# Cache-output stores moved to the SP queue, and the pool mixing matmuls alternated over two PSUM banks between the first Z projections

A Trainium2 kernel in raw Bass, reviewed for correctness before it was run.

## The reference

~~~python
import jax, jax.numpy as jnp
from jax import lax
import numpy as np
D_MODEL = 1024
BATCH = 1
SEQ = 256
DEPTH = 1
DEC_BATCH = 8
DEC_SEQ = 4
PAST_LEN = 2048
PAGE_SIZE = 128
POOL_WINDOWS = (2, 4, 8, 16)
POOL_GROUPS = len(POOL_WINDOWS)
POOL_GROUP_DIM = 128
POOL_DIM = POOL_GROUPS * POOL_GROUP_DIM
POOL_BUF = max(POOL_WINDOWS) - 1
N_HEADS = 8
HEAD_DK = 128
HEAD_DV = 128
QK_DIM = N_HEADS * HEAD_DK
V_DIM = N_HEADS * HEAD_DV
CONV_WIDTH = 4
CONV_DIM = 2 * QK_DIM + V_DIM
DELTA_CHUNK = 64
N_GROUPS = 4
EXPERTS_PER_GROUP = 8
N_EXPERTS = N_GROUPS * EXPERTS_PER_GROUP
TOP_K = 2
D_EXPERT = 256
IN_DIM = POOL_DIM + CONV_DIM + 2 * N_HEADS + V_DIM + 2 * D_MODEL
SPLITS = [int(s) for s in np.cumsum([POOL_DIM, CONV_DIM, N_HEADS, N_HEADS, V_DIM, D_MODEL])]
EPS = 1e-6
kernel_name = 'hybrid_pool_gdn_hmoe_step'
def rmsnorm(x, w):
    xf = x.astype(jnp.float32)
    y = xf * lax.rsqrt(jnp.mean(xf * xf, axis=-1, keepdims=True) + EPS)
    return (y * w.astype(jnp.float32)).astype(x.dtype)
def l2norm(x):
    xf = x.astype(jnp.float32)
    return xf * lax.rsqrt(jnp.sum(xf * xf, axis=-1, keepdims=True) + EPS)
def pool_mix(u, buf, pos0, w_pool, pool_scale):
    B, T, _ = u.shape
    ext = jnp.concatenate([buf.astype(u.dtype), u], axis=1)
    cs = jnp.cumsum(ext.astype(jnp.float32), axis=1)
    cs = jnp.pad(cs, ((0, 0), (1, 0), (0, 0)))
    pos = pos0 + jnp.arange(T)
    means = []
    for gi, win in enumerate(POOL_WINDOWS):
        sl = slice(gi * POOL_GROUP_DIM, (gi + 1) * POOL_GROUP_DIM)
        s = cs[:, POOL_BUF + 1:POOL_BUF + 1 + T, sl] - cs[:, POOL_BUF + 1 - win:POOL_BUF + 1 - win + T, sl]
        cnt = jnp.minimum(win, pos + 1).astype(jnp.float32)
        means.append(s / cnt[None, :, None])
    pooled = jnp.stack(means, axis=2) - u.astype(jnp.float32).reshape(B, T, POOL_GROUPS, POOL_GROUP_DIM)
    y = jnp.einsum('btgc,gcd->btgd', pooled.astype(u.dtype), w_pool)
    y = y * pool_scale.reshape(POOL_GROUPS, POOL_GROUP_DIM)
    return y.reshape(B, T, POOL_DIM), ext[:, -POOL_BUF:]
def causal_conv(u, buf, w_conv):
    T = u.shape[1]
    ext = jnp.concatenate([buf.astype(u.dtype), u], axis=1)
    out = ext[:, 0:T] * w_conv[0]
    for j in range(1, CONV_WIDTH):
        out = out + ext[:, j:j + T] * w_conv[j]
    return jax.nn.silu(out), ext[:, -(CONV_WIDTH - 1):]
def gated_delta_chunked(q, k, v, g, beta, s0, chunk):
    B, T, H, DK = q.shape
    DV = v.shape[-1]
    n = T // chunk
    f32 = jnp.float32
    def blocks(a):
        a = a.astype(f32).reshape((B, n, chunk) + a.shape[2:])
        return jnp.moveaxis(a, 2, 3)
    q = blocks(q) * DK ** -0.5
    k = blocks(k)
    v = blocks(v)
    g = blocks(g)
    beta = blocks(beta)
    G = jnp.cumsum(g, axis=-1)
    idx = jnp.arange(chunk)
    causal = idx[:, None] >= idx[None, :]
    strict = idx[:, None] > idx[None, :]
    decay = jnp.exp(jnp.where(causal, G[..., :, None] - G[..., None, :], -jnp.inf))
    kb = k * beta[..., None]
    A = jnp.einsum('bnhid,bnhjd->bnhij', kb, k) * decay * strict
    eye = jnp.eye(chunk, dtype=f32)
    t_inv = lax.linalg.triangular_solve(eye + A, jnp.broadcast_to(eye, A.shape),
                                        left_side=True, lower=True, unit_diagonal=True)
    w = jnp.einsum('bnhij,bnhjd->bnhid', t_inv, kb * jnp.exp(G)[..., None])
    u = jnp.einsum('bnhij,bnhjd->bnhid', t_inv, v * beta[..., None])
    q_dec = q * jnp.exp(G)[..., None]
    a_qk = jnp.einsum('bnhid,bnhjd->bnhij', q, k) * decay
    g_last = G[..., -1]
    k_dec = k * jnp.exp(g_last[..., None] - G)[..., None]
    def step(S, xs):
        w_c, u_c, qd_c, aqk_c, kd_c, gl_c = xs
        v_new = u_c - jnp.einsum('bhcd,bhde->bhce', w_c, S)
        o_c = jnp.einsum('bhcd,bhde->bhce', qd_c, S) + jnp.einsum('bhij,bhje->bhie', aqk_c, v_new)
        S = S * jnp.exp(gl_c)[..., None, None] + jnp.einsum('bhcd,bhce->bhde', kd_c, v_new)
        return S, o_c
    xs = (jnp.moveaxis(w, 1, 0), jnp.moveaxis(u, 1, 0), jnp.moveaxis(q_dec, 1, 0),
          jnp.moveaxis(a_qk, 1, 0), jnp.moveaxis(k_dec, 1, 0), jnp.moveaxis(g_last, 1, 0))
    S, o = lax.scan(step, s0.astype(f32), xs)
    o = jnp.moveaxis(jnp.moveaxis(o, 0, 1), 3, 2).reshape(B, T, H, DV)
    return o, S
def hier_moe(h, w_router_group, b_router_group, w_router_expert, b_router_expert, w_gate, w_up, w_down):
    hf = h.astype(jnp.float32)
    lg = hf @ w_router_group.astype(jnp.float32) + b_router_group.astype(jnp.float32)
    p_group = jax.nn.softmax(lg, axis=-1)
    gsel = jnp.argmax(lg, axis=-1)
    pg = jnp.take_along_axis(p_group, gsel[..., None], axis=-1)
    le = jnp.einsum('btd,dge->btge', hf, w_router_expert.astype(jnp.float32)) + b_router_expert.astype(jnp.float32)
    le_sel = jnp.take_along_axis(le, gsel[..., None, None], axis=2)[..., 0, :]
    top_v, top_i = lax.top_k(le_sel, TOP_K)
    w_k = jax.nn.softmax(top_v, axis=-1) * pg
    expert_id = gsel[..., None] * EXPERTS_PER_GROUP + top_i
    combine = jnp.sum(jax.nn.one_hot(expert_id, N_EXPERTS, dtype=jnp.float32) * w_k[..., None], axis=-2)
    a = jnp.einsum('btd,edf->btef', h, w_gate)
    b = jnp.einsum('btd,edf->btef', h, w_up)
    act = jax.nn.silu(a) * b * combine[..., None].astype(h.dtype)
    return jnp.einsum('btef,efd->btd', act, w_down)
def trunk_layer(x, pool_buf, conv_buf, s0, pos0, chunk, norm1_w, w_in, w_pool, pool_scale, w_conv, a_log,
                dt_bias, o_norm_w, w_branch_pool, w_branch_delta, w_out, norm2_w, w_router_group,
                b_router_group, w_router_expert, b_router_expert, w_gate, w_up, w_down):
    B, T, _ = x.shape
    f32 = jnp.float32
    h = rmsnorm(x, norm1_w)
    proj = jnp.einsum('btd,de->bte', h, w_in)
    u_pool, u_qkv, b_raw, a_raw, z, gate_pool, gate_delta = jnp.split(proj, SPLITS, axis=-1)
    y_pool, pool_buf_new = pool_mix(u_pool, pool_buf, pos0, w_pool, pool_scale)
    qkv, conv_buf_new = causal_conv(u_qkv, conv_buf, w_conv)
    q, k, v = jnp.split(qkv, [QK_DIM, 2 * QK_DIM], axis=-1)
    q = l2norm(q.reshape(B, T, N_HEADS, HEAD_DK))
    k = l2norm(k.reshape(B, T, N_HEADS, HEAD_DK))
    v = v.reshape(B, T, N_HEADS, HEAD_DV)
    beta = jax.nn.sigmoid(b_raw.astype(f32))
    g = -jnp.exp(a_log.astype(f32)) * jax.nn.softplus(a_raw.astype(f32) + dt_bias.astype(f32))
    o, s_new = gated_delta_chunked(q, k, v, g, beta, s0, chunk)
    o = rmsnorm(o, o_norm_w) * jax.nn.silu(z.reshape(B, T, N_HEADS, HEAD_DV).astype(f32))
    y_delta = o.reshape(B, T, V_DIM).astype(x.dtype)
    branch_pool = jnp.einsum('btc,cd->btd', y_pool, w_branch_pool)
    branch_delta = jnp.einsum('btc,cd->btd', y_delta, w_branch_delta)
    merged = jax.nn.sigmoid(gate_pool) * branch_pool + jax.nn.sigmoid(gate_delta) * branch_delta
    x = x + jnp.einsum('btd,de->bte', merged, w_out)
    x = x + hier_moe(rmsnorm(x, norm2_w), w_router_group, b_router_group, w_router_expert,
                     b_router_expert, w_gate, w_up, w_down)
    return x, pool_buf_new, conv_buf_new, s_new.astype(x.dtype)
def setup_inputs(seed: int = 0) -> dict:
    key = jax.random.key(seed)
    ks = jax.random.split(key, 28)
    f32 = jnp.float32
    L = DEPTH
    def nrm(k, shape, scale):
        return jax.random.normal(k, shape, f32) * scale
    dt = jax.random.uniform(ks[11], (L, N_HEADS), f32, 0.001, 0.1)
    return {
        'x_prompt': nrm(ks[0], (BATCH, SEQ, D_MODEL), 1.0),
        'x_sample': nrm(ks[1], (DEC_BATCH, DEC_SEQ, D_MODEL), 1.0),
        'cache_pool': nrm(ks[2], (L, DEC_BATCH, POOL_BUF, POOL_DIM), 1.0),
        'cache_conv': nrm(ks[3], (L, DEC_BATCH, CONV_WIDTH - 1, CONV_DIM), 1.0),
        'state_delta': nrm(ks[4], (L, DEC_BATCH, N_HEADS, HEAD_DK, HEAD_DV), 0.3),
        'norm1_w': 1.0 + nrm(ks[5], (L, D_MODEL), 0.02),
        'w_in': nrm(ks[6], (L, D_MODEL, IN_DIM), D_MODEL ** -0.5),
        'w_pool': nrm(ks[7], (L, POOL_GROUPS, POOL_GROUP_DIM, POOL_GROUP_DIM), POOL_GROUP_DIM ** -0.5),
        'pool_scale': 1.0 + nrm(ks[8], (L, POOL_DIM), 0.1),
        'w_conv': nrm(ks[9], (L, CONV_WIDTH, CONV_DIM), CONV_WIDTH ** -0.5),
        'a_log': jnp.log(jax.random.uniform(ks[10], (L, N_HEADS), f32, 1.0, 16.0)),
        'dt_bias': jnp.log(jnp.expm1(dt)),
        'o_norm_w': 1.0 + nrm(ks[12], (L, HEAD_DV), 0.02),
        'w_branch_pool': nrm(ks[13], (L, POOL_DIM, D_MODEL), POOL_DIM ** -0.5),
        'w_branch_delta': nrm(ks[14], (L, V_DIM, D_MODEL), V_DIM ** -0.5),
        'w_out': nrm(ks[15], (L, D_MODEL, D_MODEL), D_MODEL ** -0.5),
        'norm2_w': 1.0 + nrm(ks[16], (L, D_MODEL), 0.02),
        'w_router_group': nrm(ks[17], (L, D_MODEL, N_GROUPS), D_MODEL ** -0.5),
        'b_router_group': nrm(ks[18], (L, N_GROUPS), 0.01),
        'w_router_expert': nrm(ks[19], (L, D_MODEL, N_GROUPS, EXPERTS_PER_GROUP), D_MODEL ** -0.5),
        'b_router_expert': nrm(ks[20], (L, N_GROUPS, EXPERTS_PER_GROUP), 0.01),
        'w_gate': nrm(ks[21], (L, N_EXPERTS, D_MODEL, D_EXPERT), D_MODEL ** -0.5),
        'w_up': nrm(ks[22], (L, N_EXPERTS, D_MODEL, D_EXPERT), D_MODEL ** -0.5),
        'w_down': nrm(ks[23], (L, N_EXPERTS, D_EXPERT, D_MODEL), D_EXPERT ** -0.5),
        'final_norm_w': 1.0 + nrm(ks[24], (D_MODEL,), 0.02),
    }
def reference(x_prompt, x_sample, cache_pool, cache_conv, state_delta, norm1_w, w_in, w_pool, pool_scale,
              w_conv, a_log, dt_bias, o_norm_w, w_branch_pool, w_branch_delta, w_out, norm2_w,
              w_router_group, b_router_group, w_router_expert, b_router_expert, w_gate, w_up, w_down,
              final_norm_w):
    B, T = x_prompt.shape[0], x_prompt.shape[1]
    dt = x_prompt.dtype
    xp, xs = x_prompt, x_sample
    pool_p, conv_p, delta_p, pool_s, conv_s, delta_s = [], [], [], [], [], []
    for layer in range(DEPTH):
        lp = (norm1_w[layer], w_in[layer], w_pool[layer], pool_scale[layer], w_conv[layer], a_log[layer],
              dt_bias[layer], o_norm_w[layer], w_branch_pool[layer], w_branch_delta[layer], w_out[layer],
              norm2_w[layer], w_router_group[layer], b_router_group[layer], w_router_expert[layer],
              b_router_expert[layer], w_gate[layer], w_up[layer], w_down[layer])
        xp, pb, cb, sb = trunk_layer(
            xp, jnp.zeros((B, POOL_BUF, POOL_DIM), dt), jnp.zeros((B, CONV_WIDTH - 1, CONV_DIM), dt),
            jnp.zeros((B, N_HEADS, HEAD_DK, HEAD_DV), jnp.float32), 0, min(DELTA_CHUNK, T), *lp)
        pool_p.append(pb)
        conv_p.append(cb)
        delta_p.append(sb)
        xs, pb, cb, sb = trunk_layer(
            xs, cache_pool[layer], cache_conv[layer], state_delta[layer], PAST_LEN, xs.shape[1], *lp)
        pool_s.append(pb)
        conv_s.append(cb)
        delta_s.append(sb)
    y_prompt = rmsnorm(xp, final_norm_w)
    y_sample = rmsnorm(xs, final_norm_w)
    return (y_prompt, y_sample, jnp.stack(pool_p), jnp.stack(conv_p), jnp.stack(delta_p),
            jnp.stack(pool_s), jnp.stack(conv_s), jnp.stack(delta_s))
_drawn_inputs = setup_inputs
def setup_inputs(seed=0):
    import zlib
    import numpy as np
    out = dict(_drawn_inputs(seed))
    spreads = {}
    factors = {'b_router_expert': 5.374, 'final_norm_w': 2.856}
    for name, (base, spread) in spreads.items():
        noise = np.random.default_rng([zlib.crc32(name.encode()), seed]).standard_normal(out[name].shape)
        drawn = base * np.exp(spread * noise) if base else spread * noise
        out[name] = __import__('jax').numpy.asarray(drawn.astype(out[name].dtype))
    for name, factor in factors.items():
        out[name] = (out[name] * factor).astype(out[name].dtype)
    return out
~~~

## The kernel before

This version passed the check below.

Parts that the change does not touch are left out, as marked.

~~~python
from contextlib import ExitStack
import concourse.bass as bass
from concourse import mybir
F32 = mybir.dt.float32
I32 = mybir.dt.int32
U32 = mybir.dt.uint32
ALU = mybir.AluOpType
ACT = mybir.ActivationFunctionType
AX = mybir.AxisListType
P = 128
D = 1024
KD = D // P
TP = 256
BD, TD = 8, 4
TS = BD * TD
T = TP + TS
TILES = [P, P, TS]
NT = len(TILES)
H = 8
DK = 128
NG = 4
PBUF = 15
CW = 4
NQKV = 3 * H
POOL_C, QKV_C = 0, NG * P
AB_C = QKV_C + NQKV * P
Z_C = AB_C + 2 * H
GATE_C = Z_C + H * P
NE, NGR, EPG = 32, 4, 8
FE = 256
QE = 4
CAP = P // QE
ROUNDS = -(-T // CAP)
QUADS = NE // QE
MORE_MAX = (ROUNDS - 1) * QUADS // 2
FAR = 1.0e6
NEVER = -1.0e30
LOW = -3.0e38
RW = 8 + NE
EPS = 1e-6
SLOT = 8 * 256
RA = 6
PROJ = ([QKV_C + P * c for c in range(NQKV)] + [POOL_C + P * g for g in range(NG)]
        + [Z_C + P * h for h in range(H)] + [GATE_C + P * m for m in range(2 * KD)])
N_V, N_POOL, N_Z, N_GATE, N_PROJ = 2 * H, NQKV, NQKV + NG, NQKV + NG + H, len(PROJ)
IN_ITEMS = N_PROJ // 2
BP_ITEMS, BD_ITEMS, WO_ITEMS = 2, 4, 4
A_ITEMS = IN_ITEMS + BP_ITEMS + BD_ITEMS + WO_ITEMS
ARENA = 50560
CE = CW - 1 + TP
EW = CE + BD * (CW - 1 + TD)
PE0 = PBUF + TP
EPW = PE0 + BD * (PBUF + TD)
NACC = EW - (CW - 1)
RAWC = CE - (CW - 1)
RAWN = EW - RAWC
LEAD_GATES = 9
Z_AHEAD = 2
LATE_GATES = range(N_GATE + LEAD_GATES, N_PROJ)
TILE, HALF = 32, P // 2
BESIDE = 2
N_MERGE, N_YEV = 10, 5
BP_AT = {2 * d + 2: d for d in range(KD)}
OSQ = [n + 3 for n in range(2 * H)]
SQUARES = 2 * H + 2
SET = 4
UNITS = [(j, half) for j in range(2) for half in range(2)]
UNIT_BANKS = ((6, 7, 2, 5), (6, 7, 5, 3), (6, 7, 5, 4), (6, 7, 2, 5))
UNIT_AT = {0: 0, 1: 1, 2: 2, 5: 3}
DIAG_AT = (N_GATE + 2) // 2 + RA - 1
EVEN_GATES, ODD_GATES = (8, 9, 11, 12), (2, 3, 4, 5)
UPS, DOWNS = (13, 14, 15, 6), (7, 10, 0, 1)
N_SLOTS = 16
WO_STEPS = [(2, None)] + [(t, j) for t in range(2) for j in range(WO_ITEMS)]
LAST_STEP = len(WO_STEPS) - 1
ORDER = (2, 0, 1)
LOGIT_BANK, RANK_BANK = {2: 6, 0: 7, 1: 6}, {2: 6, 0: 7, 1: 7}
ROW_BANK = (5, 6, 7, 2)
PIECES = [(0, 0), (1, 0), (0, 1), (1, 1), (2, None)]
NY = len(PIECES)
PEEL = 2
FIRST_TURNS, TURN = 1 + NT + 2, 1 + 2 + 1 + NT
def hybrid_step(nc, x_prompt, x_sample, cache_pool, cache_conv, state_delta, norm1_w, w_in, w_pool,
                pool_scale, w_conv, a_log, dt_bias, o_norm_w, w_branch_pool, w_branch_delta, w_out,
                norm2_w, w_router_group, b_router_group, w_router_expert, b_router_expert, w_gate,
                w_up, w_down, final_norm_w, y_prompt, y_sample, new_pool_prompt, new_conv_prompt,
                new_delta_prompt, new_pool_sample, new_conv_sample, new_delta_sample):
    x_rows = [x_prompt[0, 0:P, :], x_prompt[0, P:TP, :], x_sample.rearrange("b t d -> (b t) d")]
    y_rows = [y_prompt[0, 0:P, :], y_prompt[0, P:TP, :], y_sample.rearrange("b t d -> (b t) d")]
    def dram(name, shape, dt=F32):
        return nc.dram_tensor(name, shape, dt, kind="Internal").ap()
    def image(name):
        flat = dram(name, (8 * (16 * 2 * H * P + 16),))
        blocks = flat.rearrange("(m r) -> m r", m=8)[:, 0:16 * 2 * H * P]
# ... lines 95 to 98 left out
    with ExitStack() as ctx:
        def sb(name, shape, dt=F32):
            return ctx.enter_context(nc.sbuf_tensor(name, shape, dt))
        def sem(name):
            return ctx.enter_context(nc.semaphore(name))
        ps = [ctx.enter_context(nc.psum_tensor(f"ps{i}", [P, 512], F32)) for i in range(8)]
        arena = sb("arena", [P, ARENA])
        class Cut:
            def __init__(self, at):
                self.at = at
            def take(self, n, parts=P):
                self.at += n
                assert self.at <= ARENA, self.at
                return arena[0:parts, self.at - n:self.at]
        slots = [arena[:, SLOT * i:SLOT * (i + 1)] for i in range(2 * RA)]
        low = Cut(RA * SLOT)
        AT = low.take(2 * H * P).rearrange("p (g i) -> p g i", i=P)
        X = low.take(2 * H * P)
        XT = low.take(2 * H * P).rearrange("p (g i) -> p g i", i=P)
# ... lines 118 to 120 left out
        rbd_room = low.take(4 * H * TS)
        assert low.at <= 2 * RA * SLOT
        conv_raw = arena[0:BD * (CW - 1), RA * SLOT:RA * SLOT + NQKV * P]
        pool_raw = arena[0:BD * PBUF, RA * SLOT + NQKV * P:RA * SLOT + NQKV * P + NG * P]
        pooled = Sd.rearrange("p u b v -> p (u b v)")[:, 0:NG * T].rearrange("p (g t) -> p g t", g=NG)
        St = X[:, 2 * 4 * P:2 * H * P].rearrange("p (h v) -> p h v", h=H)
        high = Cut(2 * RA * SLOT)
        base_b = high.at
        hT = high.take(KD * T).rearrange("p (k t) -> p k t", k=KD)
        merged = hT
        qkvT = high.take(NQKV * T).rearrange("p (c t) -> p c t", c=NQKV)
        zT = high.take(H * T).rearrange("p (c t) -> p c t", c=H)
        gT = high.take(2 * KD * T).rearrange("p (c t) -> p c t", c=2 * KD)
        xt = gT.rearrange("p c t -> p (c t)")[:, 0:NT * D].rearrange("p (n d) -> p n d", n=NT)
        work0 = high.at
        E = [high.take(EW) for _ in range(3)]
        EP = [high.take(EPW) for _ in range(2)]
        C = [high.take(NACC) for _ in range(2)]
        high.take(2 * T)
        sq_room = arena[:, RA * SLOT + 2 * 2 * H * P:RA * SLOT + 4 * 2 * H * P]
        SQ = [sq_room[:, T * j:T * (j + 1)] for j in range(8)]
        ss_rows = sq_room[:, T * 8:T * 9]
# ... lines 143 to 147 left out
        one_of_32 = sq_room[:, T * 9:T * 9 + 4 * 32].rearrange("p (j c) -> p j c", j=4)
        wa = [Sd.rearrange("p u b v -> p (u b v)")[:, NG * T + EPW * j:NG * T + EPW * (j + 1)] for j in range(2)]
        work1 = high.at
        stage = high.take(NQKV * P)
        b_end = high.at
        oTok = hT.rearrange("p k t -> p (k t)")[:, 0:2 * D].rearrange("p (n d) -> p n d", n=2)
        ypT = high.take(NG * T).rearrange("p (g t) -> p g t", g=NG)
        cT = rows_d.rearrange("p r h i -> p (r h i)")[:, 0:NQKV * BD * (CW - 1)].rearrange("p (c r) -> p c r", c=NQKV)
        pcT = rbd_room[:, 0:NG * BD * PBUF].rearrange("p (c r) -> p c r", c=NG)
        RB = high.take(3 * TP).rearrange("p (r t) -> p r t", r=3)
        Dt = high.take(TP)
# ... lines 159 to 195 left out
        R = [rbf[:, 0:P], rbf[:, P:2 * P]]
# ... lines 197 to 221 left out
        NQ = 7
# ... lines 223 to 245 left out
        G = b.take(NT * P).rearrange("p (n s) -> p n s", n=NT)
# ... lines 247 to 275 left out
        place = sb("place", [P, 1])
        homes = [Sd[:, 0], Sd[:, 1], rows_d, rbd_room, late_room[:, 0:BD * P]] + [stage[:, BD * P * i:BD * P * i + BD * P] for i in range(3)]
        state = [v if i < 2 else (v.rearrange("p r h i -> p (r h i)") if i == 2 else v).rearrange("p (b v) -> p b v", b=BD)
                 for i, v in enumerate(homes)]
# ... lines 280 to 300 left out
        S = Sems()
# ... lines 302 to 313 left out
        for n in range(N_PROJ):
            free[n] = (free[n - 1] if n else 0) + (2 if n < N_POOL else 3 if n < N_Z else 1)
        X_IN = {0: S["x_in"], 1: S["x_in1"], 2: S["x_in2"]}
        block = ctx.enter_context(nc.Block())
        @block.sync
        def _(sp):
            for n in ORDER:
                sp.dma_start(xt[0:TILES[n], n, :], x_rows[n]).then_inc(X_IN[n], 16)
            sp.dma_start(wab, w_in[0, :, AB_C:Z_C].rearrange("(k p) n -> p k n", p=P)).then_inc(S["misc_in"], 16)
            def diagonal_blocks():
                sp.wait_ge(S["prep_done"], H)
                sp.dma_start(a_image, AT.rearrange("p g i -> p (g i)")).then_inc(S["diag"], 16)
                sp.wait_ge(S["diag"], 16 * 2)
                for m in range(8):
                    sp.dma_start(And[16 * m:16 * m + 16, :].rearrange("g (j i) -> g j i", i=16),
                                 a_blocks[m].rearrange("j g i -> g j i")).then_inc(S["diag"], 16)
                sp.wait_ge(S["sub_done"], 1)
                for m in range(8):
                    to = x_image[16 * m:16 * m + 16, :].rearrange("i (g c) -> g i c", c=TILE)
                    sp.dma_start(to[:, :, 16 * (m % 2):16 * (m % 2) + 16],
                                 Xd[16 * m:16 * m + 16, :].rearrange("g (i c) -> g i c", i=16)).then_inc(S["diag"], 16)
                sp.wait_ge(S["diag"], 16 * 18)
                sp.wait_ge(S["sd_pe"], 2)
                sp.dma_start(X[:, 0:2 * H * TILE], x_image).then_inc(S["diag"], 16)
            for i in range(A_ITEMS):
                if i >= RA:
                    s, v = item_read(i - RA)
                    sp.wait_ge(s, v)
                to = slots[i % RA]
                if i < IN_ITEMS:
                    c = PROJ[2 * i]
                    src = w_in[0, :, c:c + 256].rearrange("(k p) n -> p k n", p=P)
                elif i < IN_ITEMS + BP_ITEMS:
                    c = 512 * (i - IN_ITEMS)
                    src = w_branch_pool[0, :, c:c + 512].rearrange("(k p) n -> p k n", p=P)
                else:
                    j = i - IN_ITEMS - BP_ITEMS
                    w = w_branch_delta if j < BD_ITEMS else w_out
                    c = 256 * (j % BD_ITEMS)
                    src = w[0, :, c:c + 256].rearrange("(k p) n -> p k n", p=P)
                sp.dma_start(to.rearrange("p (k n) -> p k n", n=src.shape[2]), src).then_inc(ring_in[i % RA], 16)
                if i == RA + 15:
                    sp.wait_ge(S["memsets"], 1)
                    sp.dma_start(x_image, X[:, 0:2 * H * TILE]).then_inc(S["diag"], 16)
                if i == DIAG_AT:
                    diagonal_blocks()
            def part_load(w, table, e, s):
                src = table[0, e] if isinstance(e, int) else table[0, bass.ds(e, 1)].rearrange("e a b -> (e a) b")
                a = src.shape[0] // P
                sp.dma_start(slots[s].rearrange("p (a n) -> p a n", a=a),
                             src.rearrange("(p a) n -> p a n", a=a)).then_inc(ring_in[s], 16)
            def gates(q, first, u):
                sp.wait_ge(S["m_gate"], q - 1)
                for e, s in enumerate(ODD_GATES if u else EVEN_GATES):
                    part_load(q, w_gate, first + e, s)
            def ups_downs(q, first):
                sp.wait_ge(S["m_up"], q)
                for e, s in enumerate(UPS):
                    part_load(q, w_up, first + e, s)
                sp.wait_ge(S["m_dn1"], q)
                for e, s in enumerate(DOWNS):
                    part_load(q, w_down, first + e, s)
            sp.wait_ge(S["y_done"], 6)
            sp.wait_ge(S["sd_out"], 16 * H)
            for e, s in enumerate(EVEN_GATES):
                part_load(0, w_gate, e, s)
            sp.wait_ge(S["bd_dve"], KD)
            for e, s in enumerate(UPS):
                part_load(0, w_up, e, s)
            for e, s in enumerate(DOWNS):
                if s == 7:
                    sp.wait_ge(S["out_dma"], 32)
                if s < RA:
                    held, v = item_read(max(i for i in range(A_ITEMS) if i % RA == s))
                    sp.wait_ge(held, v)
                part_load(0, w_down, e, s)
            for e, s in enumerate(ODD_GATES):
                held, v = item_read(max(i for i in range(A_ITEMS) if i % RA == s))
                sp.wait_ge(held, v)
                part_load(1, w_gate, QE + e, s)
# ... lines 394 to 413 left out
        def _(pool):
# ... lines 415 to 429 left out
            for u in (U4, B4, S4):
                link(nc.gpsimd.memset(u[:, :], 1.0))
                v = u[:, :].rearrange("p (b t) -> p b t", t=TD)
                link(nc.gpsimd.affine_select(out=v, in_=v, compare_op=ALU.is_ge, fill=0.0, base=0,
                                             pattern=[[-TD, BD], [0, TD]], channel_multiplier=1))
                link(nc.gpsimd.affine_select(out=v, in_=v, compare_op=ALU.is_ge, fill=0.0, base=TD - 1,
                                             pattern=[[TD, BD], [0, TD]], channel_multiplier=-1))
            for u, b0 in ((U4, 0), (S4, -1)):
                link(nc.gpsimd.affine_select(out=u[:, :], in_=u[:, :], compare_op=ALU.is_ge, fill=0.0, base=b0,
# ... lines 439 to 488 left out
            nc.gpsimd.memset(X, 0.0).then_inc(S["memsets"], 1)
            pool.wait_ge(S["pool_dve"], NG)
            pool.wait_ge(S["newp_t"], NG)
            link(nc.gpsimd.memset(Xd, 0.0))
            xd = Xd.rearrange("p (i c) -> p i c", i=16)
            nc.gpsimd.affine_select(out=xd, in_=xd, compare_op=ALU.not_equal, fill=1.0, base=0,
                                    pattern=[[1, 16], [-1, 16]], channel_multiplier=0).then_inc(S["memsets"], 1)
            def spread(v, m, n):
                return v.unsqueeze(2).to_broadcast([m, v.shape[1], n])
            pool.wait_ge(S["conv"], NQKV)
            pool.wait_ge(S["wp_pe"], NG)
            def row_masks():
                for i, v in enumerate((g_, brk, rqk[:, :, 0:H])):
# ... lines 502 to 572 left out
        def _(act):
# ... lines 574 to 591 left out
            def x_square(t):
                m = TILES[t]
                act.wait_ge(X_IN[t], 16)
                nc.scalar.activation(stage[0:m, D * t:D * t + D], xt[0:m, t, :], ACT.Square,
                                     accum_out=ss1[0:m, t:t + 1]).then_inc(S["sq_sum"], 1)
            def x_root(t):
# ... lines 598 to 605 left out
            for to, src in ((dtb, dt_bias.partition_broadcast(P).rearrange("p a b -> p (a b)")),
                            (alog, a_log.partition_broadcast(P).rearrange("p a b -> p (a b)")),
                            (wpool, w_pool[0].rearrange("g c d -> c g d")),
                            (wr[:, :, 0:NGR], w_router_group[0].rearrange("(k p) g -> p k g", k=KD)),
                            (wr[:, :, 8:RW], w_router_expert[0].rearrange("(k p) g e -> p k (g e)", k=KD)),
                            (rb_[:, 0:NGR], b_router_group.partition_broadcast(P).rearrange("p a b -> p (a b)")),
                            (rb_[:, 8:RW], b_router_expert.partition_broadcast(P).rearrange("p a b c -> p (a b c)"))):
                act.dma_start(to, src).then_inc(S["misc_in"], 16)
            act.dma_start(new_pool_sample[0, :, 0:PBUF - TD, :], cache_pool[0, :, TD:PBUF, :]).then_inc(S["out_dma"], 16)
            def evac(n):
                act.wait_ge(S["proj"], n + 1)
                src = ps[n % 2]
                if n < NQKV:
                    if n >= 3:
                        act.wait_ge(S["conv"], n - 2)
                        act.wait_ge(S["raw_t"], n - 2)
                    else:
                        act.wait_ge(S["pads"], 1)
                    dst, at, lead, w = E[n % 3], CW - 1, CE, CW - 1
                elif n < N_Z:
                    g = n - NQKV
                    if g >= 2:
                        act.wait_ge(S["pool_dve"], g - 1)
                        act.wait_ge(S["newp_t"], g - 1)
                    dst, at, lead, w = EP[g % 2], PBUF, PE0, PBUF
                if n < N_Z:
                    nc.scalar.activation(dst[:, at:at + TP], src[:, 0:TP], ACT.Copy).then_inc(S["proj_free"], 1)
                    nc.scalar.activation(dst[:, lead:].rearrange("p (b r) -> p b r", b=BD)[:, :, w:],
                                         src[:, TP:T].rearrange("p (b t) -> p b t", b=BD),
                                         ACT.Copy).then_inc(S["proj_free"], 1)
                    if n >= N_POOL:
                        nc.scalar.activation(C[n % 2][:, 0:TS], src[:, TP:T], ACT.Copy).then_inc(S["proj_free"], 1)
                elif n < N_GATE:
                    nc.scalar.activation(zT[:, n - N_Z, :], src[:, 0:T], ACT.Silu).then_inc(S["proj_free"], 1)
                else:
                    nc.scalar.activation(gT[:, n - N_GATE, :], src[:, 0:T], ACT.Tanh, scale=0.5).then_inc(S["proj_free"], 1)
            def silu(n):
                act.wait_ge(S["conv"], n + 1)
                nc.scalar.activation(qkvT[:, n, 0:TP], C[n % 2][:, 0:TP], ACT.Silu).then_inc(S["silu"], 1)
                nc.scalar.activation(qkvT[:, n, TP:T - TD].rearrange("p (b t) -> p b t", t=TD),
                                     C[n % 2][:, CE:CE + 7 * (BD - 1)].rearrange("p (b t) -> p b t", t=7)[:, :, 0:TD],
                                     ACT.Silu).then_inc(S["silu"], 1)
                nc.scalar.activation(qkvT[:, n, T - TD:T], C[n % 2][:, NACC - TD:NACC], ACT.Silu).then_inc(S["silu"], 1)
                if n < N_V:
                    if n >= 8:
                        act.wait_ge(S["ssd"], n // 4 - 1)
                    act.wait_ge(S["silu"], 3 * n + 3)
                    nc.scalar.activation(SQ[n % 8], qkvT[:, n, :], ACT.Square).then_inc(S["sqd"], 1)
            def raw_rows(j):
                act.wait_ge(S["raw_t"], 4 * j + 4)
                nc.scalar.activation(stage[0:RAWN, 512 * j:512 * j + 512], ps[2 + j % 2][0:RAWN, :],
                                     ACT.Copy).then_inc(S["raw_ev"], 1)
            for n in range(NQKV):
                evac(n)
                if n >= 1:
                    silu(n - 1)
                if n == 3:
                    act.wait_ge(S["ab_ev"], 2)
                    nc.scalar.activation(t2, t2, ACT.Exp, scale=-1.0).then_inc(S["soft"], 1)
                    nc.scalar.activation(beta, ab[:, :, 0:H], ACT.Exp, scale=-1.0).then_inc(S["soft"], 1)
                    nc.scalar.activation(alog, alog, ACT.Exp).then_inc(S["soft"], 1)
                    act.wait_ge(S["ab_ev"], 3)
                    nc.scalar.activation(t3, t4, ACT.Ln).then_inc(S["soft"], 1)
                if n == 6:
                    act.wait_ge(S["g_scal"], 1)
                    nc.scalar.activation(t1, Gc, ACT.Exp).then_inc(S["g_exp"], 1)
                    nc.scalar.activation(kds, kds, ACT.Exp).then_inc(S["g_exp"], 1)
                    nc.scalar.activation(eGl, Gl, ACT.Exp).then_inc(S["g_exp"], 1)
                    nc.scalar.activation(eGd, eGd, ACT.Exp).then_inc(S["g_exp"], 1)
                if n % 4 == 1 and n >= 5:
                    raw_rows(n // 4 - 1)
                if n == N_V + 4:
                    act.wait_ge(S["ss_sc"], 2)
                    nc.scalar.activation(rqk, rqk, ACT.Sqrt).then_inc(S["ss_sqrt"], 1)
            silu(NQKV - 1)
            raw_rows(NQKV // 4 - 1)
            act.wait_ge(S["raw_ev"], NQKV // 4)
            act.dma_start(new_conv_prompt[0, 0], stage[0:CW - 1, :]).then_inc(S["stage_out"], 16)
            for b_ in range(BD):
                at = CW - 1 + 7 * b_ + TD
                act.dma_start(new_conv_sample[0, b_], stage[at:at + CW - 1, :]).then_inc(S["stage_out"], 16)
            def rows_exp(h):
                act.wait_ge(S["dt"], h + 1)
                nc.scalar.activation(egq, ps[3 + h % 2][:, P:TP], ACT.Exp).then_inc(S["expd"], 1)
                for c in range(2):
                    v = Dt[:, P * c:P * c + P]
                    nc.scalar.activation(v, v, ACT.Exp, bias=nGc[:, c, h:h + 1]).then_inc(S["expd"], 1)
            def pool_rows(g):
                act.wait_ge(S["wp_pe"], g + 1)
                nc.scalar.activation(ypT[:, g, :], ps[7][:, 0:T], ACT.Copy,
                                     scale=smallT[:, 104 + g:105 + g]).then_inc(S["wp_ev"], 1)
            for n in range(N_POOL, N_Z):
                evac(n)
            act.wait_ge(S["stage_out"], 16 * (1 + BD))
            act.wait_ge(S["newp_t"], NG)
            nc.scalar.activation(stage[0:PBUF, 0:512], ps[2][0:PBUF, :], ACT.Copy).then_inc(S["newp_ev"], 1)
            nc.scalar.activation(stage[0:TS, 512:1024], ps[6][0:TS, :], ACT.Copy).then_inc(S["newp_ev"], 1)
            act.wait_ge(S["newp_ev"], 2)
            act.dma_start(new_pool_prompt[0, 0], stage[0:PBUF, 0:512]).then_inc(S["stage_out"], 16)
            for b_ in range(BD):
                act.dma_start(new_pool_sample[0, b_, PBUF - TD:PBUF, :],
                              stage[TD * b_:TD * b_ + TD, 512:1024]).then_inc(S["stage_out"], 16)
            for n in range(Z_AHEAD):
                evac(N_Z + n)
            for g in range(NG):
                pool_rows(g)
            act.wait_ge(S["e_cache"], NQKV + NG)
            load_states(0)
            for h in range(H):
                rows_exp(h)
                if h == 1:
                    act.wait_ge(S["decdve"], 1)
                    nc.scalar.activation(Dq, Dq, ACT.Exp).then_inc(S["dec_act"], 1)
                evac(N_Z + Z_AHEAD + h)
                if h == 1:
                    act.wait_ge(S["stage_out"], 16 * 2 * (1 + BD))
                    load_states(1)
            evac(N_Z + Z_AHEAD + H)
            for n in range(N_GATE + 3, N_GATE + LEAD_GATES):
                evac(n)
            def flat(v):
                return v.rearrange("p g c -> p (g c)")
            def inner_copies():
                act.wait_ge(S["merge"], 1)
                act.wait_ge(S["memsets"], 4)
                for i in range(2):
                    own = slice(TILE * i, TILE * i + TILE)
                    nc.scalar.activation(X64[own, :, own], Xc[own], ACT.Copy).then_inc(S["xt_ev"], 1)
            def y_middle():
                act.wait_ge(S["y_pe"], 2)
                for i in (3, 1):
                    own = slice(TILE * i, TILE * i + TILE)
                    nc.scalar.activation(flat(Yt[own]), ps[2][own, :], ACT.Copy).then_inc(S["y_ev"], 1)
            def y_outer():
                act.wait_ge(S["y_pe"], 3)
                nc.scalar.activation(flat(Y64[:, 0:H]), ps[2][HALF:P, :], ACT.Copy).then_inc(S["y_ev"], 1)
            def outer_back():
                act.wait_ge(S["xx_pe"], 3)
                nc.scalar.activation(XT[0:HALF, 0:H, HALF:P], by_tile(ps[3][0:HALF, :], HALF), ACT.Copy,
                                     scale=-1.0).then_inc(S["merge"], 1)
            for i, chained in enumerate((None, inner_copies, y_middle, None, y_outer, outer_back, None)):
# ... lines 747 to 751 left out
            def scan_vn(n):
                act.wait_ge(S["vn_pe"], n + 1)
                if n >= 2:
                    act.wait_ge(S["s_pe"], n - 1)
                nc.scalar.activation(vn[n % 2], ps[4][:, 0:P], ACT.Copy).then_inc(S["vn_ev"], 1)
            squares = [0]
            def o_square(src, t, h):
# ... lines 759 to 764 left out
            def scan_o(n):
                c, h = divmod(n, H)
                act.wait_ge(S["o_pe"], n + 1)
                src = ps[5][:, 0:P]
                nc.scalar.activation(oTok[:, c, h * P:(h + 1) * P], src, ACT.Copy, scale=rqk[:, c, h:h + 1])
                o_square(src, c, h)
            act.wait_ge(S["decdve"], 9)
# ... lines 772 to 802 left out
            def flip_evac(n):
                t, j = WO_STEPS[n]
                act.wait_ge(S["h2_t"], n + 1)
                if t == 2:
                    nc.scalar.activation(h2T[:, :, TP:T].rearrange("p (g c) t -> p c g t", c=2),
                                         ps[2][:, 0:256].rearrange("p (c g t) -> p c g t", c=2, g=4), ACT.Copy).then_inc(S["h2_ev"], 1)
                else:
                    nc.scalar.activation(h2T[:, 2 * j:2 * j + 2, P * t:P * t + P],
                                         ps[2 + n % 2][:, 0:256].rearrange("p (c t) -> p c t", c=2), ACT.Copy).then_inc(S["h2_ev"], 1)
            def root(t):
                act.wait_ge(S["z_dve"], 2 * ORDER.index(t) + 1)
                nc.scalar.activation(rs1[:, t:t + 1], rs1[:, t:t + 1], ACT.Sqrt).then_inc(S["z_root"], 1)
            def scale_rows(t):
# ... lines 816 to 818 left out
                v = v.rearrange("p k q -> p (k q)")
                nc.scalar.activation(v, v, ACT.Copy, scale=rs1[:, t:t + 1]).then_inc(S["xp"], 1)
            for n in range(len(WO_STEPS)):
                if n >= 1:
# ... lines 823 to 843 left out
            def rows_in(q, u):
                act.wait_ge(S["m_g1"], q + 1)
                wait_from(S["m_up"], q - 1)
                nc.scalar.activation(xgT[u][:, 4:8, :].rearrange("p k t -> p (k t)"), ps[1][:, :],
                                     ACT.Copy).then_inc(S["m_xg1"], 1)
            def quad_acts(i, u, final=False):
                q = 2 * i + u
# ... lines 851 to 853 left out
                act.wait_ge(S["m_aT"], q + 1)
                nc.scalar.activation(actT[u].rearrange("p c t -> p (c t)"), ps[4][:, 0:FE], ACT.Copy).then_inc(S["m_aTev"], 1)
                if not final:
                    rows_in(q + 1, 1 - u)
                act.wait_ge(S["m_dn0"], q + 1)
                wait_from(S["m_y"], q * NY)
                nc.scalar.activation(dn[:, 0:512], ps[5][:, :], ACT.Copy).then_inc(S["m_dnA"], 1)
            rows_in(0, 0)
            for i in range(PEEL):
# ... lines 863 to 888 left out
        def _(pe):
# ... lines 890 to 911 left out
            def proj(n, beside=None):
                item = n // 2
                if n % 2 == 0:
                    pe.wait_ge(ring_in[item % RA], 16 * (item // RA + 1))
                if n >= 2:
                    pe.wait_ge(S["proj_free"], free[n - 2])
                w = slots[item % RA].rearrange("p (k n) -> p k n", k=KD)
                for k in range(KD):
                    if n == 0:
# ... lines 921 to 937 left out
            def raw_flip(n):
# ... lines 939 to 941 left out
                if n % 4 == 0 and j >= 2:
                    pe.wait_ge(S["raw_ev"], j - 1)
                flip(ps[2 + j % 2][0:RAWN, P * (n % 4):P * (n % 4) + P], E[n % 3][:, RAWC:EW], P).then_inc(S["raw_t"], 1)
            for n in range(NQKV + 1):
                if n < NQKV:
                    proj(n)
                if n == 0:
                    pe.wait_ge(S["small_ev"], 1)
                    pe.wait_ge(S["cache_in"], 32)
                    for c in range(NQKV):
                        last = flip(ps[(5, 2)[c // 12]][:, 24 * (c % 12):24 * (c % 12) + 24], conv_raw[:, c * P:(c + 1) * P], 24)
                        if c % 12 == 11:
                            last.then_inc(S["small_t"], 1)
                    for g in range(NG):
                        last = flip(ps[4][:, 120 * g:120 * g + 120], pool_raw[:, g * P:(g + 1) * P], 120)
                    last.then_inc(S["small_t"], 1)
# ... lines 958 to 973 left out
                    for t in range(2):
                        mm(ps[6][:, 64 + 8 * t:72 + 8 * t], triU, g_[:, t], start=True, stop=True)
                        mm(ps[6][:, 96 + 8 * t:104 + 8 * t], ones, g_[:, t], start=True, stop=True)
                    mm(ps[6][0:TS, 80:88], U4[:, :], g_[0:TS, 2], start=True, stop=True)
                    mm(ps[6][0:TS, 112:120], B4[:, :], g_[0:TS, 2], start=True, stop=True)
                    mm(ps[6][:, 128:192], ones[0:TS, :], gbd[0:TS].rearrange("p h b -> p (h b)"),
                       start=True, stop=True).then_inc(S["pe_G"], 1)
                if n >= 1:
                    raw_flip(n - 1)
                if n % 4 == 1 and 5 <= n <= N_V + 1:
                    squares(n // 4 - 1)
                if n == N_V + 3:
                    squares_back()
            def new_pool(g):
                pe.wait_ge(S["proj_free"], free[N_POOL + g])
                if g == 0:
                    pe.wait_ge(S["raw_ev"], NQKV // 4)
                    pe.wait_ge(S["g_scal"], 1)
                flip(ps[2][0:PBUF, g * P:(g + 1) * P], EP[g % 2][:, TP:TP + PBUF], P)
                flip(ps[6][0:TS, g * P:(g + 1) * P], C[g % 2][:, 0:TS], P).then_inc(S["newp_t"], 1)
            def pool_mix(g):
                pe.wait_ge(S["pool_dve"], g + 1)
                if g == 0:
                    pe.wait_ge(S["ss_sc"], 2)
                else:
                    pe.wait_ge(S["wp_ev"], g)
                mm(ps[7][:, 0:T], wpool[:, g, :], pooled[:, g, :], start=True, stop=True).then_inc(S["wp_pe"], 1)
            for g in range(NG):
                proj(N_POOL + g)
                if g >= 1:
                    new_pool(g - 1)
            new_pool(NG - 1)
            for n in range(Z_AHEAD):
                proj(N_Z + n)
            for g in range(NG):
                pool_mix(g)
            def prep(h):
                pe.wait_ge(S["rb"], 2 * h + 2)
                if h >= 2:
                    pe.wait_ge(S["prep_done"], h - 1)
                mm(ps[3 + h % 2][:, :], ones, RB[:, 0:2, :].rearrange("p r t -> p (r t)"), start=True,
                   stop=True).then_inc(S["rows"], 1)
                for c in range(2):
                    last = mm(ps[5 + h % 2][:, TP * c:TP * c + TP].rearrange("p (r t) -> p r t", r=2),
                              qkvT[:, H + h, P * c:P * c + P], qkvT[:, h:h + H + 1:H, P * c:P * c + P],
                              start=True, stop=True)
                last.then_inc(S["qk_pe"], 1)
            QUAD = [slice(TS * g, TS * g + TS) for g in range(SET)]
            def sample_rows():
                pe.wait_ge(S["decrb"], 3)
                pe.wait_ge(S["wp_ev"], NG)
                for g, own in enumerate(QUAD):
                    mm(ps[7][own, 0:6 * TS], ones[0:TS, 0:TS], rbd[:, g].rearrange("p r j i -> p (r j i)"), start=True, stop=True)
                for h in range(H):
                    j, g = divmod(h, SET)
                    at = 6 * TS + 2 * TS * j
                    last = mm(ps[7][QUAD[g], at:at + 2 * TS].rearrange("p (r t) -> p r t", r=2), qkvT[:, H + h, TP:T],
                              qkvT[:, h:h + H + 1:H, TP:T], start=True, stop=True)
                last.then_inc(S["dec_pe"], 1)
            def sample_tiles(n, at, w, left, right):
                pe.wait_ge(S["decdve"], n)
                for j in range(2):
                    for g, own in enumerate(QUAD):
                        last = mm(ps[7][own, at + w * j:at + w * j + w], left[own, j, :], right(own, j), start=True, stop=True)
                last.then_inc(S["dec_pe"], 1)
            def state_products(j):
                pe.wait_ge(S["newp_ev"], 2)
                pe.wait_ge(S["zb"], j + 1)
                pe.wait_ge(S[f"s_in{j}"], 16 * SET)
                for i in range(2):
                    for b_ in range(BD):
                        for g, own in enumerate(QUAD):
                            at = 2 * P * i + P * j
                            last = mm(ps[2][own, at:at + P], zb[:, g, i, TS * b_:TS * b_ + TS], state[SET * j + g][:, b_, :],
                                      start=(b_ == 0), stop=(b_ == BD - 1))
                last.then_inc(S["sd_pe"], 1)
            def sample_flips():
# ... lines 1051 to 1056 left out
                last.then_inc(S["dec_pe"], 1)
            pe.wait_ge(S["silu"], 3 * NQKV)
            for h in range(H):
                proj(N_Z + Z_AHEAD + h)
# ... lines 1061 to 1080 left out
            TILES_AT = [slice(TILE * i, TILE * i + TILE) for i in range(4)]
# ... lines 1082 to 1193 left out
            def ring_wait(item):
                pe.wait_ge(ring_in[item % RA], 16 * (item // RA + 1))
            def branch_pool(d):
                item = IN_ITEMS + d // 4
# ... lines 1198 to 1446 left out
        def _(dve):
            V = nc.vector
# ... lines 1449 to 1491 left out
            def conv(n):
                dve.wait_ge(S["proj_free"], free[n])
                dve.wait_ge(S["e_cache"], n + 1)
                if n >= 2:
                    dve.wait_ge(S["silu"], 3 * (n - 1))
                e, c = E[n % 3], C[n % 2]
                link(V.tensor_scalar(c, e[:, 0:NACC], smallT[:, n:n + 1], None, ALU.mult))
# ... lines 1499 to 1662 left out
            def state_adds(u):
                j, half = UNITS[u]
                dve.wait_ge(S["sdn_pe"], u + 1)
                for g in range(SET):
                    dve.wait_ge(S["sd_mul"], SET * j + g + 1)
                    v = state[SET * j + g][:, 4 * half:4 * half + 4, :].rearrange("p b e -> p (b e)")
                    V.tensor_tensor(v, v, ps[UNIT_BANKS[u][g]][:, :], ALU.add).then_inc(S["sdn_dve"], 1)
            dve.wait_ge(S["silu"], 3 * NQKV)
            dve.wait_ge(S["small_ev"], 4)
            dve.wait_ge(S["wp_pe"], NG)
            for h in range(H):
                prep(h)
# ... lines 1675 to 1959 left out
_INS = ['x_prompt', 'x_sample', 'cache_pool', 'cache_conv', 'state_delta', 'norm1_w', 'w_in', 'w_pool', 'pool_scale',
# ... lines 1961 to 1963 left out
_OUTS = [(1, TP, D), (BD, TD, D), (1, 1, PBUF, NG * P), (1, 1, CW - 1, NQKV * P), (1, 1, H, DK, DK),
         (1, BD, PBUF, NG * P), (1, BD, CW - 1, NQKV * P), (1, BD, H, DK, DK)]
def kernel(**inputs):
# ... lines 1967 to 1972 left out
    for name in _INS:
        a = _np.ascontiguousarray(inputs[name])
        arrays[f"in_{name}_dram"] = a
        args.append(nc.dram_tensor(f"in_{name}_dram", a.shape, _mybir.dt.from_np(a.dtype), kind="ExternalInput").ap())
    for i, shape in enumerate(_OUTS):
        args.append(nc.dram_tensor(f"out_{i}_dram", shape, _mybir.dt.float32, kind="ExternalOutput").ap())
# ... lines 1979 to 1982 left out
~~~

## The change

The scalar engine no longer issues the eighteen small stores of the new convolution and pool caches. SP issues them from inside its weight-load loop, after items 18 and 19, behind `raw_ev` and `newp_ev`. The four pool-mix matmuls now alternate between PSUM banks 7 and 4, so the next product can run while the previous one is scaled out, and they are placed two by two behind the two early Z projections. The aim is to free the scalar engine's instruction stream and break the serial matmul–evacuate chain on one bank.

~~~diff
--- before.py
+++ after.py
@@ -66,8 +66,10 @@
 SET = 4
 UNITS = [(j, half) for j in range(2) for half in range(2)]
 UNIT_BANKS = ((6, 7, 2, 5), (6, 7, 5, 3), (6, 7, 5, 4), (6, 7, 2, 5))
 UNIT_AT = {0: 0, 1: 1, 2: 2, 5: 3}
+MIX_BANK = (7, 4)
+CONV_AT = NQKV // 2 + RA
 DIAG_AT = (N_GATE + 2) // 2 + RA - 1
 EVEN_GATES, ODD_GATES = (8, 9, 11, 12), (2, 3, 4, 5)
 UPS, DOWNS = (13, 14, 15, 6), (7, 10, 0, 1)
 N_SLOTS = 16
@@ -334,8 +336,20 @@
                                  Xd[16 * m:16 * m + 16, :].rearrange("g (i c) -> g i c", i=16)).then_inc(S["diag"], 16)
                 sp.wait_ge(S["diag"], 16 * 18)
                 sp.wait_ge(S["sd_pe"], 2)
                 sp.dma_start(X[:, 0:2 * H * TILE], x_image).then_inc(S["diag"], 16)
+            def store_conv():
+                sp.wait_ge(S["raw_ev"], NQKV // 4)
+                sp.dma_start(new_conv_prompt[0, 0], stage[0:CW - 1, :]).then_inc(S["stage_out"], 16)
+                for b_ in range(BD):
+                    at = CW - 1 + 7 * b_ + TD
+                    sp.dma_start(new_conv_sample[0, b_], stage[at:at + CW - 1, :]).then_inc(S["stage_out"], 16)
+            def store_pool():
+                sp.wait_ge(S["newp_ev"], 2)
+                sp.dma_start(new_pool_prompt[0, 0], stage[0:PBUF, 0:512]).then_inc(S["stage_out"], 16)
+                for b_ in range(BD):
+                    sp.dma_start(new_pool_sample[0, b_, PBUF - TD:PBUF, :],
+                                 stage[TD * b_:TD * b_ + TD, 512:1024]).then_inc(S["stage_out"], 16)
             for i in range(A_ITEMS):
                 if i >= RA:
                     s, v = item_read(i - RA)
                     sp.wait_ge(s, v)
@@ -354,8 +368,12 @@
                 sp.dma_start(to.rearrange("p (k n) -> p k n", n=src.shape[2]), src).then_inc(ring_in[i % RA], 16)
                 if i == RA + 15:
                     sp.wait_ge(S["memsets"], 1)
                     sp.dma_start(x_image, X[:, 0:2 * H * TILE]).then_inc(S["diag"], 16)
+                if i == CONV_AT:
+                    store_conv()
+                if i == CONV_AT + 1:
+                    store_pool()
                 if i == DIAG_AT:
                     diagonal_blocks()
             def part_load(w, table, e, s):
                 src = table[0, e] if isinstance(e, int) else table[0, bass.ds(e, 1)].rearrange("e a b -> (e a) b")
@@ -678,38 +696,29 @@
                     act.wait_ge(S["ss_sc"], 2)
                     nc.scalar.activation(rqk, rqk, ACT.Sqrt).then_inc(S["ss_sqrt"], 1)
             silu(NQKV - 1)
             raw_rows(NQKV // 4 - 1)
-            act.wait_ge(S["raw_ev"], NQKV // 4)
-            act.dma_start(new_conv_prompt[0, 0], stage[0:CW - 1, :]).then_inc(S["stage_out"], 16)
-            for b_ in range(BD):
-                at = CW - 1 + 7 * b_ + TD
-                act.dma_start(new_conv_sample[0, b_], stage[at:at + CW - 1, :]).then_inc(S["stage_out"], 16)
             def rows_exp(h):
                 act.wait_ge(S["dt"], h + 1)
                 nc.scalar.activation(egq, ps[3 + h % 2][:, P:TP], ACT.Exp).then_inc(S["expd"], 1)
                 for c in range(2):
                     v = Dt[:, P * c:P * c + P]
                     nc.scalar.activation(v, v, ACT.Exp, bias=nGc[:, c, h:h + 1]).then_inc(S["expd"], 1)
             def pool_rows(g):
                 act.wait_ge(S["wp_pe"], g + 1)
-                nc.scalar.activation(ypT[:, g, :], ps[7][:, 0:T], ACT.Copy,
+                nc.scalar.activation(ypT[:, g, :], ps[MIX_BANK[g % 2]][:, 0:T], ACT.Copy,
                                      scale=smallT[:, 104 + g:105 + g]).then_inc(S["wp_ev"], 1)
+            act.wait_ge(S["silu"], 3 * NQKV)
             for n in range(N_POOL, N_Z):
                 evac(n)
             act.wait_ge(S["stage_out"], 16 * (1 + BD))
             act.wait_ge(S["newp_t"], NG)
             nc.scalar.activation(stage[0:PBUF, 0:512], ps[2][0:PBUF, :], ACT.Copy).then_inc(S["newp_ev"], 1)
             nc.scalar.activation(stage[0:TS, 512:1024], ps[6][0:TS, :], ACT.Copy).then_inc(S["newp_ev"], 1)
-            act.wait_ge(S["newp_ev"], 2)
-            act.dma_start(new_pool_prompt[0, 0], stage[0:PBUF, 0:512]).then_inc(S["stage_out"], 16)
-            for b_ in range(BD):
-                act.dma_start(new_pool_sample[0, b_, PBUF - TD:PBUF, :],
-                              stage[TD * b_:TD * b_ + TD, 512:1024]).then_inc(S["stage_out"], 16)
             for n in range(Z_AHEAD):
                 evac(N_Z + n)
-            for g in range(NG):
-                pool_rows(g)
+                pool_rows(2 * n)
+                pool_rows(2 * n + 1)
             act.wait_ge(S["e_cache"], NQKV + NG)
             load_states(0)
             for h in range(H):
                 rows_exp(h)
@@ -994,24 +1003,26 @@
             def pool_mix(g):
                 pe.wait_ge(S["pool_dve"], g + 1)
                 if g == 0:
                     pe.wait_ge(S["ss_sc"], 2)
-                else:
-                    pe.wait_ge(S["wp_ev"], g)
-                mm(ps[7][:, 0:T], wpool[:, g, :], pooled[:, g, :], start=True, stop=True).then_inc(S["wp_pe"], 1)
+                if g >= 2:
+                    pe.wait_ge(S["wp_ev"], g - 1)
+                mm(ps[MIX_BANK[g % 2]][:, 0:T], wpool[:, g, :], pooled[:, g, :], start=True, stop=True).then_inc(S["wp_pe"], 1)
             for g in range(NG):
                 proj(N_POOL + g)
                 if g >= 1:
                     new_pool(g - 1)
             new_pool(NG - 1)
             for n in range(Z_AHEAD):
                 proj(N_Z + n)
-            for g in range(NG):
-                pool_mix(g)
+                pool_mix(2 * n)
+                pool_mix(2 * n + 1)
             def prep(h):
                 pe.wait_ge(S["rb"], 2 * h + 2)
                 if h >= 2:
                     pe.wait_ge(S["prep_done"], h - 1)
+                if h == 0:
+                    pe.wait_ge(S["wp_ev"], NG)
                 mm(ps[3 + h % 2][:, :], ones, RB[:, 0:2, :].rearrange("p r t -> p (r t)"), start=True,
                    stop=True).then_inc(S["rows"], 1)
                 for c in range(2):
                     last = mm(ps[5 + h % 2][:, TP * c:TP * c + TP].rearrange("p (r t) -> p r t", r=2),
~~~

## The check

The check is the build for the chip, then a run in the instruction-level simulator with its race detector on. The run must end, and the outputs must be finite and agree with the reference within bounds. The ways it can end:

A. it passes
B. a data race: two accesses to the same memory (SBUF, PSUM or DRAM) that nothing orders, a PSUM bank conflict among them
C. a semaphore race: a wait that different increments can meet, or an increment or clear that is not ordered with a wait and can change what the wait sees
D. deadlock or hang: instructions wait on each other for ever, whether the build finds the cycle, the simulator stops, or the run times out
E. NaN or inf turns up in an output or on the way
F. wrong values: finite, but they differ from the reference by more than the check allows
G. a read of memory that was never written or still holds another tile's data, or an access out of bounds
H. the build refuses the kernel: no space, an operand or instruction that the hardware rules do not allow, or a check of the builder such as low-precision accumulation
I. the chip stops the program with an error

## The review, before the run

Constants: `NQKV`=24, `N_POOL`=24, `N_Z`=28, `RA`=6, `CONV_AT`=18, `DIAG_AT`=24, `Z_AHEAD`=2, `NG`=4.

**SP blocking inside the load loop (deadlock).**
- At i=18 SP has waited for item 12 (projections 24 and 25). It loads item 18, then waits `raw_ev` ≥ 6.
- The sixth `raw_ev` comes from `raw_rows(5)`. That needs `raw_t` 24, which PE gives in loop trip n=24, before `proj(24)`. No item beyond 11 is involved.
- ACT then runs `evac(24..27)` and waits `stage_out` ≥ 144. SP reaches i=18 once `proj(25)` is done, which needs only `free[23]`. There is no cycle.
- At i=19 SP needs item 13 (`proj(27)`, `free[25]`), then `newp_ev` ≥ 2. ACT gives that after `stage_out` 144 and `newp_t` 4. PE needs items up to 13 for this, and SP has already loaded up to 19.
- `proj(28)` and `proj(29)` use item 14, also loaded. The later SP waits (`memsets`, `diag`) come after.

**`stage`.**
- Writers from `raw_rows` up to `load_states(1)` are, in order, `raw_rows`, the two new-pool copies, then `load_states(1)`.
- The conv stores read after SP's `raw_ev` wait. The copies overwrite only after `stage_out` ≥ 16·9 = 144, which also covers ACT's removed `raw_ev` wait.
- The pool stores read after `newp_ev` ≥ 2. `load_states(1)` follows `stage_out` ≥ 288 = 16·18.
- Pool stores cannot help meet the 144, because their `newp_ev` follows that wait on ACT. All nine stores of a batch are awaited together, so a partial count proves nothing by accident. The Trainium skill's DMA page says only the full 16 per transfer means landed data, and both thresholds are full sums.

**Same-engine hazards on ACT.**
- `evac(24)` and `evac(25)` overwrite `C[0]` and `C[1]`, which `silu(22)` and `silu(23)` read. The removed `raw_ev` wait used to order this.
- The new `act.wait_ge(S["silu"], 3 * NQKV)` replaces it. Each `silu` call adds three, so 72 is exactly the last value.
- `raw_rows(5)` may still be in flight then, but it touches only `ps[3]` and `stage`, which the pool evacuations do not use.
- With ACT's `newp_ev` wait gone, `ps[2]` is still guarded by PE's `newp_ev` wait in `state_products`. `ps[6]` is next written by `prep(1)`, after `wp_ev` 4, whose increments follow the copies on ACT.

**Bank 4, the place that deserves the least trust.**
- Its earlier visible use is the `pool_raw` flips at n=0. Their evacuation feeds `pcT`, then the cache columns of `EP` (`e_cache`), then the DVE pooling, then `pool_dve`. `pool_mix(1)` waits `pool_dve` ≥ 2, so the old read is ordered through that chain. The middle of it is in omitted lines.
- If the square sums use this bank, `ss_sc` ≥ 2, taken at g=0, stands before the write at g=1.
- Next use: `prep(1)` writes `ps[4]`. The new `if h == 0: pe.wait_ge(S["wp_ev"], NG)` puts all four `pool_rows` reads ahead of every `prep`.
- Bank 7: `sample_rows` keeps its own `wp_ev` ≥ `NG` wait.

**Mix counts.**
- `pool_mix(2)` waits `wp_ev` ≥ 1, so bank 7 was read by `pool_rows(0)`. `pool_mix(3)` waits ≥ 2, so bank 4 was read by `pool_rows(1)`. `g - 1` is the right threshold for two banks.
- ACT order is evac 28, rows 0 and 1, evac 29, rows 2 and 3. PE order is proj 28, mix 0 and 1, proj 29, mix 2 and 3. The two match and neither waits ahead of the other.
- `proj(29)` needs `free[27]`, already given. The `proj_free` order is unchanged.
- The Trainium skill's PSUM page forbids two engines in one bank and quadrant at once. ACT on bank 7 beside PE on bank 4 or on `ps[n % 2]` is clear of that.

**Other.**
- `load_states(0)` overwrites `pooled` only after `pool_rows(3)` waited `wp_pe` 4.
- Writer and reader both index `MIX_BANK[g % 2]`. Each product is one 288-column `start=True, stop=True` group, within a bank. Arithmetic is unchanged.
- The DMA slices are the same as before and legal from SP. New names are defined before use.

Chances: A 0.87, B 0.06, C 0.01, D 0.03, E 0.003, F 0.012, G 0.005, H 0.007, I 0.003.
Forecast: A.

## The result

The version passed the check. It also gave the right result on a Trainium2 chip.

## An earlier try

An earlier version of this change failed with a data race:

~~~text
RaceCondition: Single-core race (core 0)
WRITE(arena) without proper synchronization with prior op READ(arena) which is Activation instruction #167, but this WRITE is only synchronized with Activation instructions through #166.
Prior Instruction I-1061 : ACT Activation wait:S[conv]>=23 out=[dt.float32@arena_set+33216:[[50560, 128], [1, 256]]] in=[dt.float32@arena_set+42495:[[50560, 128], [1, 256]], 0, 1, 0] func=ActivationFunctionType.Silu  update:S[silu]++1
Current Instruction I-1073 : ACT Activation out=[dt.float32@arena_set+42495:[[50560, 128], [1, 32]]] in=[dt.float32@ps0_set+256:[[512, 128], [1, 32]], 0, 1, 0] func=ActivationFunctionType.Copy  update:S[proj_free]++1
~~~

From that version to this one:

~~~diff
--- before.py
+++ after.py
@@ -701,18 +701,19 @@
                 act.wait_ge(S["dt"], h + 1)
                 nc.scalar.activation(egq, ps[3 + h % 2][:, P:TP], ACT.Exp).then_inc(S["expd"], 1)
                 for c in range(2):
                     v = Dt[:, P * c:P * c + P]
                     nc.scalar.activation(v, v, ACT.Exp, bias=nGc[:, c, h:h + 1]).then_inc(S["expd"], 1)
             def pool_rows(g):
                 act.wait_ge(S["wp_pe"], g + 1)
                 nc.scalar.activation(ypT[:, g, :], ps[MIX_BANK[g % 2]][:, 0:T], ACT.Copy,
                                      scale=smallT[:, 104 + g:105 + g]).then_inc(S["wp_ev"], 1)
+            act.wait_ge(S["silu"], 3 * NQKV)
             for n in range(N_POOL, N_Z):
                 evac(n)
             act.wait_ge(S["stage_out"], 16 * (1 + BD))
             act.wait_ge(S["newp_t"], NG)
             nc.scalar.activation(stage[0:PBUF, 0:512], ps[2][0:PBUF, :], ACT.Copy).then_inc(S["newp_ev"], 1)
             nc.scalar.activation(stage[0:TS, 512:1024], ps[6][0:TS, :], ACT.Copy).then_inc(S["newp_ev"], 1)
             for n in range(Z_AHEAD):
                 evac(N_Z + n)
                 pool_rows(2 * n)
@@ -1013,19 +1014,19 @@
             new_pool(NG - 1)
             for n in range(Z_AHEAD):
                 proj(N_Z + n)
                 pool_mix(2 * n)
                 pool_mix(2 * n + 1)
             def prep(h):
                 pe.wait_ge(S["rb"], 2 * h + 2)
                 if h >= 2:
                     pe.wait_ge(S["prep_done"], h - 1)
-                if h == 1:
+                if h == 0:
                     pe.wait_ge(S["wp_ev"], NG)
                 mm(ps[3 + h % 2][:, :], ones, RB[:, 0:2, :].rearrange("p r t -> p (r t)"), start=True,
                    stop=True).then_inc(S["rows"], 1)
                 for c in range(2):
                     last = mm(ps[5 + h % 2][:, TP * c:TP * c + TP].rearrange("p (r t) -> p r t", r=2),
                               qkvT[:, H + h, P * c:P * c + P], qkvT[:, h:h + H + 1:H, P * c:P * c + P],
                               start=True, stop=True)
                 last.then_inc(S["qk_pe"], 1)
             QUAD = [slice(TS * g, TS * g + TS) for g in range(SET)]
~~~

## Which parts matter

Each of these was run through the same check:

- the change without its part at lines 338 to 358 (from `for i in range(A_ITEMS):`) of the kernel before: deadlocked ("DeadlockException: Deadlock detected! / simulate(): machine quiescent with 21 timeline(s) still parked — deadlock: /   core 0 I-1072: parked on SemWait { wait: SyncWait { sync_type: semaphore, id: 177, ant_name: Some("stage_out"), wait_mode: sem_ge_imm, wait_value: Some(144), wait_reg: None }, receive_overhead_ns: 4 }")
- the change without its part at lines 695 to 711 (from `nc.scalar.activation(ypT[:, g, :], ps[7][:, 0:T], ACT.Copy,`) of the kernel before: failed with a data race ("RaceCondition: Single-core race (core 0) / WRITE(arena) without proper synchronization with prior op READ(arena) which is Activation instruction #167, but this WRITE is only synchronized with Activation instructions through #166. / Prior Instruction I-1061 : ACT Activation wait:S[conv]>=23 out=[dt.float32@arena_set+33216:[[50560, 128], [1, 256]]] in=[dt.float32@arena_set+42495:[[50560, 128], [1, 256]], 0, 1, 0] func=ActivationFunctionType.Silu  update:S[silu]++1")
- the change without its part at lines 998 to 1000 (from `else:`) of the kernel before: gave wrong values ("output 0 (1, 256, 1024): relative error 4.869e-01 (under 2e-2 is asked for); farthest at (0, 124, 650): 7.7526774406433105 for 0.6573353409767151 / output 1 (8, 4, 1024): relative error 4.955e-01 (under 2e-2 is asked for); farthest at (4, 3, 224): 3.540818691253662 for -3.3879318237304688 / output 2 (1, 1, 15, 512): relative error 2.201e-06 (under 2e-2 is asked for); farthest at (0, 0, 1, 208): -2.9676766395568848 for -2.9676971435546875")

## Why

**The C buffers on the scalar engine.** `evac(24)` and `evac(25)` write `C[0]` and `C[1]` with `nc.scalar.activation(C[n % 2][:, 0:TS], ...)`. `silu(22)` and `silu(23)` read the same buffers. The kernel before had `act.wait_ge(S["raw_ev"], NQKV // 4)` on that engine after the last `raw_rows`, and waiting for that later scalar instruction covered both reads. The change takes that wait away with the stores.

Two runs show that program order on the scalar engine does not satisfy the check. The earlier try, and the run without lines 695 to 711, both report a write not ordered behind the same `Silu` read. That read carries `wait:S[conv]>=23`; `silu(n)` waits `n + 1`, so it is `silu(22)`. In the earlier try the write printed reads `ps0` at 256 and covers 32 columns, which is the third copy of `evac(24)`.

The best sync visible in the printed code without the new wait comes through `conv(23)`, whose signal `silu(23)` waits for and which itself waits `silu` ≥ 66 and `proj_free` ≥ `free[23]`. That reaches `silu(21)` and `evac(23)`, the instructions just before `silu(22)`. This fits "through #166" against #167.

`act.wait_ge(S["silu"], 3 * NQKV)` closes it: three increments per call over 24 calls make 72. A bound of 69 would cover `silu(22)` but leave `silu(23)` open against `evac(25)` (not run).

**The moved stores.** In the printed lines SP is now the only engine that raises `stage_out`. Without its part, one reported timeline is parked on `stage_out` at 144. Each batch has nine transfers, so 144 and 288 are full sums. The second batch follows `newp_ev` ≥ 2, which the scalar engine gives only after passing 144, so it cannot help meet that wait.

Position matters because SP blocks inside its load loop.
- The sixth `raw_ev` needs projection 23, which is item 11. A conv store placed before item 11 would hold back weights it depends on.
- The scalar engine parks at 144 after `evac(27)`. In code order the tensor engine can still pass `proj(29)`, item 14, but then stops at `pool_mix(2)`, which waits `wp_ev` ≥ 1.
- SP at item 18 waits only for item 12, so it arrives. At item 21 it would wait for item 15, behind that stop. These limits are counted from the code, taking `item_read` (omitted) to mean the item's projections; other positions were not run.

**Banks 7 and 4.** Producer and reader must pick the same bank. With lines 998 to 1000 left as before, the products stay in bank 7 while odd `pool_rows` read bank 4. Outputs 0 and 1 were then off by about 0.49 and 0.50, and output 2 was still right. No race was reported in that run, so the detector did not guard against this slip.

In the passing version `pool_mix(2)` waits `wp_ev` ≥ 1 and `pool_mix(3)` waits ≥ 2, which are the reads of banks 7 and 4 two products earlier.

**Leaving bank 4.** `prep(1)` is the next visible writer of `ps[4]`, and `sample_rows` waits for bank 7 itself. The new wait for `wp_ev` ≥ `NG` in `prep(0)` stands before the write of `prep(1)`; the call of `sample_rows` is in omitted lines. The earlier try had it at `h == 1`, which also stands before that write. It stopped on the C race, so no run tells whether `h == 1` would have been enough; lines left out between `proj` and `prep` may matter.

**Not settled.** No run isolates the `h == 0` placement, or the silu wait alone with everything else final. The earlier try differs from the passing version in exactly those two places, and its message concerns only the C buffers.

## On a chip

The version gave the right result on a Trainium2 chip, so the open question of correct output there is answered for the run made. A correct result does not show that orderings hold under every timing, and whether the C-buffer overlap of the earlier try would do harm on a chip was not run. Whether the change saves time is not shown either.

## The review in hindsight

The forecast was right. The step that decided it was under the scalar-engine hazards: "The removed `raw_ev` wait used to order this", followed by the check that 72 is the last `silu` value. The earlier try failed at exactly that hazard, with `silu(22)` and `evac(24)` on `C[0]`.

The stores were also closed properly, by tracing which item each wait depends on and by counting 144 and 288. The line "Writer and reader both index `MIX_BANK[g % 2]`" closed what the third run broke.

The ranking can be questioned. Bank 4 was named as the place deserving least trust, with the reason that part of its chain is in omitted lines, while the C buffers got two short points. The removed wait was the one whose side effect was easiest to lose. The review also did not work out how far the SP stores could move before blocking; it showed only that items 18 and 19 work.

## What to carry to other kernels

When instructions move to another engine, list every wait that leaves with them and ask which later writes relied on it; a wait for a store may also have ordered the old engine against itself. The check wants such an order by a wait or an explicit drain even between two compute instructions of one engine such as the scalar engine, as the earlier try shows. When a buffer is split over two banks, change writer and reader together: a mismatch ran to the end here with wrong values and no race report. A wait moved into a load loop must stand after the loads its signal depends on, and before the loop itself needs the engine that is waiting for the moved work.
